# A change to a kernel

A Trainium2 kernel in raw Bass. Each change is traced through the code before it is run; then its result is given, and at the end why.

## The inputs

From the reference program:

~~~python
D_MODEL = 1024
BATCH = 1
SEQ = 256
DEPTH = 1
PLE_DIM = 256
D_POOL = 512
POOL_WINDOWS = (2, 4, 8, 16)
N_POOL_GROUPS = len(POOL_WINDOWS)
POOL_GROUP = D_POOL // N_POOL_GROUPS
D_ATTN = D_MODEL - D_POOL
N_HEADS = 8
HEAD_DIM = D_ATTN // N_HEADS
MOBA_BLOCK = 256
MOBA_TOPK = 3
Q_CHUNK = 32
NUM_BUCKETS = 32
MAX_DISTANCE = 128
D_FF = 2816
CONV_WIDTH = 3
EPS = 1e-6
D_IN = D_POOL + 3 * D_ATTN
DEPTH_2 = 2
N_MEM = 256
N_MIXERS = 3
HEAD_DIM_2 = 64
MIX_HEADS = 12
MIX_WIDTH = MIX_HEADS * HEAD_DIM_2
XA_HEADS = 4
XA_WIDTH = XA_HEADS * HEAD_DIM_2
OUT_IN = MIX_WIDTH + XA_WIDTH
ROPE_THETA = 500000.0
ROT_DIM = HEAD_DIM_2 // 4
LN_EPS = 1e-5
RMS_EPS = 1e-6
DEEPNORM_ALPHA = (2.0 * DEPTH_2) ** 0.25
DEEPNORM_BETA = (8.0 * DEPTH_2) ** -0.25
NSA_KV_HEADS = 4
NSA_GROUP = MIX_HEADS // NSA_KV_HEADS
NSA_KV_WIDTH = NSA_KV_HEADS * HEAD_DIM_2
CMP_LEN = 32
CMP_STRIDE = 16
CMP_HIDDEN = 128
SEL_BLOCK = 64
SEL_TOPK = 16
WINDOW = 512
NSA_QBLOCK = 32
MLA_Q_RANK = 256
def setup_inputs(seed=0):
    out = dict(first_inputs(seed))
    for name, value in second_inputs(seed + 1).items():
        if name != "x":
            out[name + "_2"] = value
    return out
def setup_inputs(seed=0):
    import zlib
    import numpy as np
    out = dict(_drawn_inputs(seed))
    spreads = {}
    factors = {'conv_b': 3.584,
     'nsa_cmp_pe_2': 6.227,
     'mla_q_norm_2': 8.0,
     'mla_kv_norm_2': 8.0,
     'moe_b_grp_2': 6.314,
     'moe_b_exp_2': 8.0}
    for name, (base, spread) in spreads.items():
        noise = np.random.default_rng([zlib.crc32(name.encode()), seed]).standard_normal(out[name].shape)
        drawn = base * np.exp(spread * noise) if base else spread * noise
        out[name] = __import__('jax').numpy.asarray(drawn.astype(out[name].dtype))
    for name, factor in factors.items():
        out[name] = (out[name] * factor).astype(out[name].dtype)
    return out
~~~

## The kernel

This version passes the check below. Parts that the changes do not touch are left out, as marked.

~~~python
from contextlib import ExitStack
import numpy as np
import concourse.bass as bass
from concourse import mybir
F32 = mybir.dt.float32
F32R = mybir.dt.float32r
I32 = mybir.dt.int32
ALU = mybir.AluOpType
ACT = mybir.ActivationFunctionType
AX = mybir.AxisListType
T, D = 256, 1024
KC = 8
# ... lines 13 to 16 left out
CAP = 64
NCMP = 15
TWO_PI_INV = float(np.float32(1.0 / (2.0 * np.pi)))
MAGIC = float(1.5 * 2.0 ** 23)
def two_pi_parts():
    parts, rest = [], 2.0 * np.pi
    for _ in range(4):
        m, e = np.frexp(rest)
        p = np.ldexp(np.floor(m * 512.0) / 512.0, e)
        parts.append(float(p))
        rest -= p
    return parts
def constants():
    ident = np.eye(128, dtype=np.float32)
# ... lines 31 to 55 left out
    row = np.broadcast_to(row, (128, row.size))
    return np.ascontiguousarray(np.concatenate(
        [ident, causal, np.ascontiguousarray(cok).reshape(128, 30), row, ident[::-1],
         (p < np.arange(128)[None, :]).astype(np.float32), np.ones((128, 128), np.float32),
         np.broadcast_to(np.arange(CAP, dtype=np.float32) - 1000.0, (128, CAP)),
         np.concatenate([np.eye(CAP)] * 2)], axis=1), np.float32), onehot
C_ID, C_MASK, C_COK, C_INV, C_CNT, C_RANK, C_FLIP, C_UP, C_ONE, C_IOTA = 0, 128, 384, 414, 438, 502, 506, 634, 762, 890
C_TWO = C_IOTA + CAP
C_ALL = C_TWO + CAP
class Queue:
# ... lines 66 to 68 left out
    def wait(self, *toks):
        for tok in toks:
            if tok is None:
                continue
            if isinstance(tok, list):
                self.wait(*tok)
                continue
            sem, n = tok
            if self.seen.get(sem.name, 0) < n:
                self.seen[sem.name] = n
                self.ops.append(("wait", sem, n))
    def do(self, fn, *toks, inc=True):
        self.wait(*toks)
        if self.serial and self.count:
            self.wait((self.sem, self.count))
        if not inc:
            self.ops.append(("op", fn, None, 0))
            return None
        self.count += 1
        self.ops.append(("op", fn, self.sem, 1))
        return (self.sem, self.count)
    def dma(self, fn, sem, *toks):
        self.wait(*toks)
        self.ops.append(("op", fn, sem, 16))
    def emit(self, eng, ops=None):
        for op in self.ops if ops is None else ops:
            if op[0] == "wait":
# ... lines 96 to 102 stand in the diff
            elif op[0] == "level":
                eng.drain()
                eng.sem_inc(self.sem, op[1])
            else:
                ins = op[1](eng)
                if op[2] is not None:
                    ins.then_inc(op[2], op[3])
class Place:
    made = []
    def __init__(self, ap):
        self.ap, self.free = ap, []
        Place.made.append(self)
class Slot:
    def __init__(self, ap, sems):
        self.ap, self.halves = ap, [Place(ap[:, 0:2048]), Place(ap[:, 2048:4096])]
# ... lines 118 to 122 left out
    free = property(None, give)
class Ring:
    def __init__(self, places):
        self.places, self.at = places, 0
    def take(self):
        p = self.places[self.at % len(self.places)]
        self.at += 1
        return p
def build(nc, ins, out, const, onehot, scratch):
    ctx = ExitStack()
    Place.made.clear()
    with ctx:
# ... lines 135 to 138 left out
        PE, V, S, G, SP = (Queue(sem(n)) for n in ("s_pe", "s_dve", "s_act", "s_pool", "s_sp"))
        G.serial = V.serial = S.serial = True
        banks = [Place(ctx.enter_context(nc.psum_tensor(f"ps{i}", [128, 512], F32))) for i in range(8)]
        work = Ring(banks[0:4])
# ... lines 143 to 145 left out
        for i in range(NSLOT):
            if i == NSLOT - 2:
                with ExitStack() as same:
                    cuts = Ring([Place([same.enter_context(nc.sbuf_tensor(f"{n}{j}", [128, 1024], F32R))
                                        for n in ("phi", "plo")]) for j in range(4)])
            slots.append(Slot(sb(f"w{i}", [128, 4096]), (sem(f"s_wa{i}"), sem(f"s_wb{i}"))))
        wring, mring = Ring(slots[:NSLOT - 2]), Ring(slots)
# ... lines 153 to 156 left out
        def fork(count, tok, short, long):
            queues = (PE, V, S, G, SP)
# ... lines 159 to 161 left out
            rings = (wring, mring, cuts, work, Lb, Pb, Tb)
            at = [r.at for r in rings]
            free = [list(p.free) for p in Place.made]
            n0, pre = [h.n for p in slots for h in p.halves], list(ahead)
            ends = []
            for path in (short, long):
                for q, (c, seen, _) in zip(queues, start):
# ... lines 169 to 171 left out
                for p, f in zip(Place.made, free):
# ... lines 173 to 181 left out
            for k, q in enumerate(queues):
                two = [e[0][k] for e in ends]
                q.count = max(c for c, _, _ in two) + 1
                if q is SP:
                    q.count -= 1
                else:
                    for c, _, ops in two:
# ... lines 189 to 192 left out
            for p in Place.made:
                p.free = list(join)
            return join
        def stream(*parts, halves=False):
            if ahead:
                return ahead.pop(0)
            sl = (mring if halves else wring).take()
            toks = []
            for h, (dst, src) in zip(sl.halves, parts):
                SP.dma(lambda e, d=dst(sl.ap), s=src: e.dma_start(d, s), h.sem,
# ... lines 203 to 215 left out
        hT = sb("hT", [128, KC, T])
# ... lines 217 to 239 left out
        ident = cst[:, C_ID:C_ID + 128]
# ... lines 241 to 248 left out
        def ar(n):
            a = arena[:, ar_at[0]:ar_at[0] + n]
            ar_at[0] += n
            assert ar_at[0] <= 12360
            return a
# ... lines 254 to 311 left out
        def gain(i, row, after=None):
            g = gains[i]
            G.dma(lambda e, a=g.ap, r=row: e.dma_start(a[:, :], r.partition_broadcast(128)), g.sem, g.free, after)
# ... lines 315 to 327 left out
        def evac(dst, src, tok, scale=None, eng=None):
            if eng is None:
                flip[0] ^= 1
                eng = "S" if flip[0] else "V"
            if eng == "S":
                if scale is None:
                    return S.do(lambda e: e.copy(dst, src), tok)
                return S.do(lambda e: e.mul(dst, src, scale), tok)
            if scale is None:
                return V.do(lambda e: e.tensor_copy(dst, src), tok)
            return V.do(lambda e: e.tensor_scalar(dst, src, scale, None, ALU.mult), tok)
        def evac2(dst, src, tok, scale=None):
# ... lines 340 to 412 left out
        def turn_row(t, src, dst, tok, eng=None):
# ... lines 414 to 468 left out
        def out_proj(pair, ltok, use, row):
# ... lines 470 to 473 left out
            for t in range(2):
                for j, (pc, k) in enumerate(pcs):
                    PE.wait(k)
                    for q in range(2):
                        d = three(bks[t].ap[:, :], [a[:, 2 * j + q, t * 128:t * 128 + 128] for a in pair],
                                  [a[:, q * 512:q * 512 + 512] for a in pc.ap], j == 0 and q == 0, j == 3 and q == 1,
                                  inc=q == 1)
# ... lines 481 to 523 left out
        def attention(jobs, ready, pair_out):
            n = len(jobs)
            for i in range(n + 3):
# ... lines 527 to 568 left out
                if 2 <= i <= n + 1:
# ... lines 570 to 573 left out
                    for o, (q, s) in enumerate(todo):
                        d = PE.do(lambda e, o=o, q=q, s=s, b=bk.ap, P=j["P"].ap: e.transpose(
                            b[:, o * 128:o * 128 + 128], P[:, q * 256 + s * 128:q * 256 + s * 128 + 128], ident),
                            inc=(o == len(todo) - 1))
# ... lines 578 to 582 left out
                if i >= 3:
# ... lines 584 to 591 left out
                    for o, (l, r) in enumerate(mm):
                        d = PE.do(lambda e, o=o, l=l, r=r, b=ob.ap, hp=hp, t=t, n=len(mm): e.matmul(
                            b[hp:hp + 64, t * 128:t * 128 + 128], l, r, start=(o == 0), stop=(o == n - 1)),
                            inc=(o == len(mm) - 1))
# ... lines 596 to 641 left out
        bk = work.take()
# ... lines 643 to 645 left out
        bk.free = [T_col]
# ... lines 647 to 654 left out
        for k in range(3):
            a1 = V.do(lambda e, k=k: e.tensor_scalar(ang[:, k, :], inv, posf[:, k:k + 1], None, ALU.mult), a0, T_cst)
# ... lines 657 to 671 left out
        def rope(x1, x2, k, lo, hi, heads, tmp, tok, p=128):
            n = hi - lo
            c, s = trig[0:p, 0, k, lo:hi], trig[0:p, 1, k, lo:hi]
            for _ in heads:
                c, s = c.unsqueeze(1), s.unsqueeze(1)
            c, s = c.broadcast_to([p, *heads, n]), s.broadcast_to([p, *heads, n])
            V.wait(tok, T_trig)
            V.do(lambda e: e.tensor_tensor(tmp[0], x1, c, ALU.mult))
            V.do(lambda e: e.tensor_tensor(tmp[1], x2, s, ALU.mult))
            V.do(lambda e: e.tensor_tensor(tmp[2], x1, s, ALU.mult))
            a = V.do(lambda e: e.tensor_tensor(tmp[3], x2, c, ALU.mult))
            V.do(lambda e: e.tensor_tensor(x1, tmp[0], tmp[1], ALU.subtract), a)
            return V.do(lambda e: e.tensor_tensor(x2, tmp[2], tmp[3], ALU.add))
        a = G.do(lambda e: e.memset(relx[32:33, :], 1.0))
        bk = work.take()
# ... lines 687 to 689 left out
        bk.free = [k]
# ... lines 691 to 697 left out
        bk = work.take()
        d = PE.do(lambda e, b=bk.ap: e.transpose(b[:, 0:32], pes[0:32, :], ident[0:32, 0:32]), bk.free)
        T_peT = V.do(lambda e, b=bk.ap: e.tensor_copy(peT, b[:, 0:32]), d)
        bk.free = [T_peT]
# ... lines 702 to 709 left out
        def keep(dst, key, scale=None):
# ... lines 711 to 746 left out
        for g in range(4):
            src, tok = uT[:, g, :], toks["u"]
            for s in range(g + 1):
                sh = 1 << s
                dst = (pA, pB)[s % 2]
# ... lines 752 to 820 left out
            def take(c, b, d, u=u, two=two):
                two.append((b, d, []))
                if c == 1:
                    conv(u, two)
                return two[c][2]
            feat3((hTr, yTr), T_h2, 512, lambda c, h: h * 256 + c * 128, take)
        bk = work.take()
# ... lines 828 to 832 left out
        bk.free = [T_pT]
# ... lines 834 to 854 left out
        for pc, _ in pcs:
# ... lines 856 to 870 left out
        sl.free = [d]
# ... lines 872 to 897 left out
        def turn_cols(src, c0, chunks, dst, tok, scale=None, step=128, eng=None):
            res = []
            for c in range(0, chunks, 2):
                bk = work.take()
                PE.wait(bk.free, tok)
                m = min(2, chunks - c)
                for q in range(2 * m):
                    cc, t = c + q // 2, q % 2
                    a = src[:, t, c0 + cc * step:c0 + cc * step + 128]
                    d = PE.do(lambda e, b=bk.ap, q=q, a=a: e.transpose(b[:, q * 128:q * 128 + 128], a, ident),
                              inc=(q == 2 * m - 1))
                k = evac(dst[:, c:c + m, :], bk.ap[:, 0:m * 256].rearrange("p (c t) -> p c t", c=m), d, scale, eng)
# ... lines 910 to 921 left out
        r2 = [sm(2) for _ in range(5)]
        pick = sm(32).rearrange("p (t g j) -> p t g j", t=2, g=4)
        gate = sm(32).rearrange("p (t n) -> p t n", t=2)
        rank = cst[:, C_RANK:C_RANK + 4].unsqueeze(1).broadcast_to([128, 2, 4])
        def bc(a, n=4):
            return a.unsqueeze(2).broadcast_to([128, 2, n])
        def first_max(dst, src, mx, tok):
# ... lines 929 to 932 left out
            return V.do(lambda e: e.tensor_tensor(dst, c4, bc(r2[4]), ALU.is_equal), a)
# ... lines 934 to 936 left out
        def moe(i, tok, after):
# ... lines 938 to 941 left out
            def unit(kind, ex):
                w = ins[{"g": "moe_w_gate_2", "u": "moe_w_up_2", "d": "moe_w_down_2"}[kind]][i, ex]
# ... lines 944 to 953 left out
            def weights(kind, ex):
                assert todo.pop(0) == (kind, ex)
                sl, wt = stream(*unit(kind, ex), halves=True)
                return sl, wt, wview(sl, 4, 1024) if kind == "d" else wview(sl, KC, 512)
            parts, dn, cut = [], {}, [0]
            def split(eng=V):
# ... lines 960 to 962 left out
                kind, j = "gu"[r // 4], r % 4
                cut[0] += 1
                if j == 0:
                    if kind == "u" and ex:
                        dn[ex - 1] = weights("d", ex - 1)
                    now[:] = weights(kind, ex)
                sl, wt, wv = now
# ... lines 970 to 973 left out
                a = S.do(lambda e: e.copy(hi[:, :, :], src), wt, pc.free)
                k = eng.do(lambda e: e.tensor_tensor(lo[:, :, :], src, hi[:, :, :].bitcast(F32), ALU.subtract), a, wt)
                if j % 2:
                    sl.halves[j // 2].free = [k]
                parts.append((pc, k))
            now = []
            lgT = Lb.take()
            for t in range(2):
                T_xT = turn_row(t, x, hT, tok[t], "SV"[t])
                bk = work.take()
                PE.wait(bk.free, T_xT, T_small)
                for k in range(KC):
                    d = PE.do(lambda e, b=bk.ap, t=t, k=k: e.matmul(
                        b[0:20, 0:128], wge[:, i, k, :], hT[:, k, t * 128:t * 128 + 128],
                        start=(k == 0), stop=(k == KC - 1)), inc=(k == KC - 1))
                kl = S.do(lambda e, b=bk.ap, t=t: e.copy(lgT.ap[0:20, t * 128:t * 128 + 128], b[0:20, 0:128]), d, lgT.free)
# ... lines 990 to 996 stand in the diff
                d = PE.do(lambda e, b=bk.ap, t=t: e.transpose(
                    b[:, t * 20:t * 20 + 20], lgT.ap[0:20, t * 128:t * 128 + 128], ident[0:20, 0:20]), inc=(t == 1))
            lgT.free = [d]
            a = V.do(lambda e, b=bk.ap: e.tensor_tensor(
                lg, b[:, 0:40].rearrange("p (t n) -> p t n", t=2),
                bge[:, i, :].unsqueeze(1).broadcast_to([128, 2, 20]), ALU.add), d)
            bk.free = [a]
            gmax, gs, m1, m2 = r2[0], r2[1], r2[2], r2[3]
            a = first_max(ohg, lg[:, :, 0:4], gmax, a)
            a = V.do(lambda e: e.tensor_tensor(
                pick, lg[:, :, 4:20].rearrange("p t (g j) -> p t g j", g=4),
                ohg.unsqueeze(3).broadcast_to([128, 2, 4, 4]), ALU.mult), a)
# ... lines 1009 to 1013 left out
            sel = V.do(lambda e: e.tensor_tensor(
                pick, ohg.unsqueeze(3).broadcast_to([128, 2, 4, 4]), oh1.unsqueeze(2).broadcast_to([128, 2, 4, 4]),
                ALU.mult), a)
            def gates():
# ... lines 1018 to 1027 left out
                return V.do(lambda e: e.tensor_tensor(
                    gate.rearrange("p t (g j) -> p t g j", g=4), ohg.unsqueeze(3).broadcast_to([128, 2, 4, 4]),
                    w4.unsqueeze(2).broadcast_to([128, 2, 4, 4]), ALU.mult))
            bk = work.take()
            up, one = cst[:, C_UP:C_UP + 128], cst[:, C_ONE:C_ONE + 128]
            PE.wait(bk.free, sel)
            for col, rows_, l, t, first, last in ((0, 128, up, 0, True, True), (16, 128, one, 0, True, False),
                                                  (16, 128, up, 1, False, True), (32, 1, one[:, 0:1], 0, True, False),
                                                  (32, 1, one[:, 0:1], 1, False, True)):
                d = PE.do(lambda e, b=bk.ap, c=col, r=rows_, l=l, t=t, f=first, z_=last: e.matmul(
                    b[0:r, c:c + 16], l, pick[:, t, :, :].rearrange("p g j -> p (g j)"), start=f, stop=z_), inc=last)
# ... lines 1039 to 1044 left out
            def short():
                todo[:] = order[1:]
                ur, yb = Ring(banks[0:2]), banks[2:4]
                P4 = hT[:, :, :].rearrange("p c t -> p (c t)").rearrange("p (t e s) -> p t e s", t=2, e=16)
                Pg4 = z[:, :, :].rearrange("p t (e s) -> p t e s", e=16)
                kP = []
                def places(e0, e1):
                    n = e1 - e0
                    for t in range(2):
                        io = cst[:, C_IOTA:C_IOTA + CAP].unsqueeze(1).broadcast_to([128, n, CAP])
                        pt = pos[:, t * 16 + e0:t * 16 + e1].unsqueeze(2).broadcast_to([128, n, CAP])
# ... lines 1056 to 1059 left out
                def gather(p, hf):
# ... lines 1061 to 1065 left out
                    for c in range(4):
                        for t in range(2):
                            d = PE.do(lambda e, b=bk.ap, c=c, t=t, kc=4 * hf + c: e.matmul(
                                b[:, c * 128:c * 128 + 128], x[:, t, kc * 128:kc * 128 + 128],
                                P4[:, t, 2 * p:2 * p + 2, :].rearrange("p e s -> p (e s)"),
                                start=(t == 0), stop=(t == 1)), inc=(c == 3 and t == 1))
                    def keep():
                        v = xg.ap.rearrange("p (e k h s) -> p h k e s", e=2, k=KC, h=2)
                        b4 = bk.ap[:, :].rearrange("p (c e s) -> p c e s", c=4, e=2)
                        part = [[v[:, h, 4 * hf:4 * hf + 4, ee, :] for h in range(2)] for ee in range(2)]
                        for ee, (hi, lo) in enumerate(part):
                            k = S.do(lambda e, hi=hi, ee=ee: e.copy(hi, b4[:, :, ee, :]), d, xg.free)
                        V.wait(k)
                        for ee, (hi, lo) in enumerate(part):
                            k = V.do(lambda e, hi=hi, lo=lo, ee=ee: e.tensor_tensor(
                                lo, b4[:, :, ee, :], hi.bitcast(F32), ALU.subtract))
# ... lines 1082 to 1084 left out
                def way_back(p):
                    bk, bt = ur.take(), bts.take()
                    PE.wait(bk.free, kG)
                    for t in range(2):
                        d = PE.do(lambda e, b=bk.ap, t=t: e.transpose(
                            b[:, t * 128:t * 128 + 128], Pg4[:, t, 2 * p:2 * p + 2, :].rearrange("p e s -> p (e s)"),
                            ident), inc=(t == 1))
# ... lines 1092 to 1140 left out
                for ex in range(16):
# ... lines 1142 to 1144 left out
                    for gv in range(2):
                        bk = ur.take()
                        PE.wait(bk.free)
                        for j in range(4):
                            pc, kp = parts.pop(0)
                            PE.wait(kp, kx[j // 2])
                            for q in range(2):
                                c0 = (ex % 2) * 1024 + (2 * j + q) * 128
                                for w in pc.ap:
                                    d = PE.do(lambda e, b=bk.ap, xg=xg.ap, c0=c0, w=w, q=q, f=(j == 0 and q == 0
                                              and w is pc.ap[0]), z_=(j == 3 and q == 1 and w is pc.ap[1]): e.matmul(
                                        b[:, :], xg[:, c0:c0 + 128], w[:, q, :], start=f, stop=z_),
                                        inc=(q == 1 and w is pc.ap[1]))
# ... lines 1158 to 1160 left out
                            if prev is not None:
                                for _ in range((0, 1, 1, 2, 2, 1, 1, 0)[4 * gv + j]):
                                    next(prev)
                        r = (Lb, Pb)[gv].take()
                        k = evac(r.ap[:, :], bk.ap[:, :], [d, *r.free], eng="S")
# ... lines 1166 to 1182 left out
                    for gv, (r, k) in enumerate(raw):
                        PE.wait(k)
                        for f in range(4):
                            d = PE.do(lambda e, b=bk.ap, o=(gv * 4 + f) * CAP, r=r.ap, f=f: e.matmul(
                                b[:, o:o + CAP], r[:, f * 128:f * 128 + 128], cst[:, C_TWO:C_TWO + CAP],
                                start=True, stop=True), inc=(f == 3))
# ... lines 1189 to 1191 left out
                    a = S.do(lambda e, b=bk.ap, t=tm.ap: e.activation(t, b[:, 0:4 * CAP], ACT.Silu), d, tm.free)
                    a = V.do(lambda e, b=bk.ap, t=tm.ap, h=hd.ap: e.tensor_tensor(
                        h, t, b[:, 4 * CAP:8 * CAP], ALU.mult), a, hd.free)
# ... lines 1195 to 1198 left out
                for _ in prev:
# ... lines 1200 to 1202 left out
            def long():
                todo[:] = order[1:]
                bk = work.take()
                PE.wait(bk.free, T_gates)
                for t in range(2):
                    d = PE.do(lambda e, b=bk.ap, t=t: e.transpose(
                        b[0:16, t * 128:t * 128 + 128], gate[:, t, :], ident), inc=(t == 1))
                T_gT = V.do(lambda e, b=bk.ap: e.tensor_copy(gT[0:16, :], b[0:16, 0:256]), d)
                bk.free = [T_gT]
                def down(ex, hd, toks_h, sl, wt, wv):
# ... lines 1213 to 1215 left out
                    for f in range(4):
                        for o in range(4):
                            t, hf = o // 2, o % 2
                            d = PE.do(lambda e, o=o, t=t, hf=hf, f=f, wv=wv, hd=hd.ap: e.matmul(
                                acc[o].ap[:, :], hd[:, f * 256 + t * 128:f * 256 + t * 128 + 128],
                                wv[:, f, hf * 512:hf * 512 + 512], start=(ex == 0 and f == 0),
                                stop=(ex == 15 and f == 3)), inc=(f == 3 and o == 3))
# ... lines 1223 to 1225 left out
                for ex in range(16):
                    hd = hds.take()
                    sg, gt_, wg = weights("g", ex) if ex else gate0
                    dw = weights("d", ex - 1) if ex else None
                    su, ut_, wu = weights("u", ex)
                    bk = work.take()
                    d = PE.do(lambda e, b=bk.ap, ex=ex: e.matmul(
                        b[:, 0:256], ident[0:16, ex:ex + 1].broadcast_to([16, 128]), gT[0:16, :],
                        start=True, stop=True), bk.free, T_gT)
                    gbc = gbcs.take()
                    kb = S.do(lambda e, b=bk.ap, g=gbc.ap: e.copy(g, b[:, 0:256]), d, gbc.free)
                    bk.free = [kb]
                    toks_h = []
                    for f in range(4):
                        bk = work.take()
                        PE.wait(bk.free, gt_, ut_)
                        for gv, wv in ((0, wg), (1, wu)):
                            for k in range(KC):
                                d = PE.do(lambda e, b=bk.ap, gv=gv, wv=wv, k=k, f=f: e.matmul(
                                    b[:, gv * 256:gv * 256 + 256], wv[:, k, f * 128:f * 128 + 128], hT[:, k, :],
                                    start=(k == 0), stop=(k == KC - 1)), inc=(gv == 1 and k == KC - 1))
                        tm = tms.take()
                        a = S.do(lambda e, b=bk.ap, t=tm.ap: e.activation(t, b[:, 0:256], ACT.Silu), d, tm.free)
                        a = V.do(lambda e, b=bk.ap, t=tm.ap: e.tensor_tensor(t, t, b[:, 256:512], ALU.mult), a)
                        bk.free = [a]
                        k = G.do(lambda e, t=tm.ap, g=gbc.ap, h=hd.ap, f=f: e.tensor_tensor(
                            h[:, f * 256:f * 256 + 256], t, g, ALU.mult), a, kb, hd.free)
# ... lines 1253 to 1259 stand in the diff
                down(*prev, *weights("d", 15))
                fetch([(u, False) for u in after])
            ends = fork(most_i, T_most, short, long)
            res = []
            for t in range(2):
                for hf in range(2):
                    acc[2 * t + hf].free = [add_stats(t, hf, acc[2 * t + hf].ap, ends)]
                res.append(ln_row(t, i, 1))
            if i == 0:
# ... lines 1269 to 1275 left out
        pj = ar(2 * NP).rearrange("p (t n) -> p t n", t=2)
        qT2 = ar(6 * T).rearrange("p (c t) -> p c t", c=6)
        xqT = ar(2 * T).rearrange("p (c t) -> p c t", c=2)
        ksT = ar(5 * T).rearrange("p (c t) -> p c t", c=5)
        kwT = ar(5 * T).rearrange("p (c t) -> p c t", c=5)
        kvf = ar(4 * T)
        kvX = [a[:, 0:5, :] for a in (hT, yT)]
# ... lines 1283 to 1285 left out
        tmp4 = [sm(96) for _ in range(4)]
        pv = []
        T_ar = T_x3
        for c in range(6):
            n = 512 if c < 5 else 36
            def keep_pj(t, b, tok, c=c, n=n):
                k = evac(pj[:, t, c * 512:c * 512 + n], b[:, 0:n], [tok, *T_ar])
# ... lines 1293 to 1296 left out
        for kv in range(2):
            X, done = kvX[kv], []
            done.append(G.do(lambda e, X=X: e.memset(X[:, 4, :], 0.0), pv))
            done.append(G.do(lambda e, X=X, kv=kv: e.tensor_copy(X[:, 4, 0:32:2], peT[:, kv * 16:kv * 16 + 16]), T_peT))
            for c in range(0, 5, 2):
                bk = work.take()
                PE.wait(bk.free, pv)
                m = min(2, 5 - c)
                for q in range(2 * m):
                    c0 = 704 + kv * 256 + (c + q // 2) * 64
                    d = PE.do(lambda e, b=bk.ap, q=q, c0=c0: e.transpose(
                        b[:, q * 128:q * 128 + 128], pj[:, q % 2, c0:c0 + 128], ident), inc=(q == 2 * m - 1))
                w = bk.ap[:, 0:m * 256].rearrange("p (c t) -> p c t", c=m)
                lo = 1 if c == 0 else 0
                k = S.do(lambda e, X=X, c=c, m=m, w=w, lo=lo: e.copy(X[0:64, c + lo - 1:c + m - 1, :], w[0:64, lo:m, :]), d)
                if c < 4:
                    k = S.do(lambda e, X=X, c=c, w=w: e.copy(X[64:128, c:c + 2, 0:T - 1], w[64:128, :, 1:T]))
                bk.free = [k]
                done.append(k)
            done.append(G.do(lambda e, X=X: e.memset(X[64:128, 0:4, T - 1:T], 0.0)))
            T_kc.append(done)
        for t in range(2):
            h12 = pj[:, t, 0:768].rearrange("p (h d) -> p h d", h=12)
            tq = [a.rearrange("p (h d) -> p h d", h=12) for a in tmp4]
            k = rope(h12[:, :, 0:8], h12[:, :, 8:16], t, 0, 8, [12], tq, [*pv, d])
            for b0 in (1280, 1792):
                h4 = pj[:, t, b0:b0 + 256].rearrange("p (h d) -> p h d", h=4)
                tk = [a[:, 0:32].rearrange("p (h d) -> p h d", h=4) for a in tmp4]
                k = rope(h4[:, :, 0:8], h4[:, :, 8:16], t, 0, 8, [4], tk, None)
# ... lines 1326 to 1329 left out
        kcp = ar(384)
        kcm = [kcp[:, 64:320].rearrange("p (h d) -> p h d", h=4), ar(256).rearrange("p (h d) -> p h d", h=4)]
        kcB = sm(180).rearrange("p (a c q n) -> p a c q n", a=2, c=3, q=2)
        T_zero = G.do(lambda e: e.memset(kcB, 0.0), T_ar)
        T_pad = [G.do(lambda e, a=a: e.memset(kcp[:, a:a + 64], 0.0), T_ar) for a in (0, 320)]
# ... lines 1335 to 1337 left out
        for kv in range(2):
            wv = sl.ap[:, kv * 2048:kv * 2048 + 2048].rearrange("p (c h) -> p c h", c=16)
            bk = work.take()
            PE.wait(wt, T_kc[kv], bk.free)
            for c in range(16):
                d = PE.do(lambda e, b=bk.ap, c=c, kv=kv, wv=wv: e.matmul(
                    b[:, 0:75].rearrange("p (h n) -> p h n", h=5), wv[:, c, :], kvX[kv][:, :, 2 * c:2 * c + 225:16],
                    start=(c == 0), stop=(c == 15)), inc=(c == 15))
            if kv == 1:
                sl.free = [d]
            S.do(lambda e, b=bk.ap, kv=kv: e.copy(hs[:, kv:kv + 1], b[:, 60:61]), d)
            a = S.do(lambda e, b=bk.ap, kv=kv: e.activation(hid[:, kv, :], b[:, 0:60], ACT.Silu, bias=hs[:, kv:kv + 1]))
            bk.free = [a]
            bk = work.take()
# ... lines 1352 to 1363 left out
        bk = work.take()
# ... lines 1365 to 1376 left out
        bk.free = [T_kcT]
        pc = [ar(180).rearrange("p (h n) -> p h n", h=12) for _ in range(2)]
        T_pc, T_ex, cms = [], [], [sm(48).rearrange("p (q h) -> p q h", q=4)] * 2
        for t in range(2):
            bk = work.take()
            PE.wait(bk.free, T_q, T_kcT)
            for c in range(6):
                d = PE.do(lambda e, b=bk.ap, c=c, t=t: e.matmul(
                    b[:, c * 30:c * 30 + 30], qT2[:, c, t * 128:t * 128 + 128],
                    kcB[:, c // 3, c % 3, :, :].rearrange("p q n -> p (q n)"), start=True, stop=True), inc=(c == 5))
            p3, cm = pc[t], cms[t]
            a = V.do(lambda e, b=bk.ap, p3=p3, t=t: e.scalar_tensor_tensor(
                p3, b[:, 0:180].rearrange("p (h n) -> p h n", h=12), -1.0,
                cbias[:, t, :].unsqueeze(1).broadcast_to([128, 12, NCMP]), ALU.mult, ALU.add), d, T_cb)
            bk.free = [a]
            a = V.do(lambda e, cm=cm, p3=p3: e.tensor_reduce(cm[:, 0, :], p3, AX.X, ALU.max), a)
            a = V.do(lambda e, cm=cm, p3=p3: e.tensor_tensor(
                p3, p3, cm[:, 0, :].unsqueeze(2).broadcast_to([128, 12, NCMP]), ALU.subtract), a)
# ... lines 1395 to 1398 left out
        T_xq = turn_cols(pj, 2340, 2, xqT, pv, -0.125, eng="S")
        for t in range(2):
            p3, cm = pc[t], cms[t]
            okb = cok[:, t, :].unsqueeze(1).broadcast_to([128, 12, NCMP])
# ... lines 1403 to 1408 left out
            a = V.do(lambda e, cm=cm, p3=p3: e.tensor_tensor(
                p3, p3, cm[:, 3, :].unsqueeze(2).broadcast_to([128, 12, NCMP]), ALU.mult), a)
            T_pc.append(a)
        for c in range(6):
            bk = work.take()
            PE.wait(bk.free, T_pc)
            for q in range(4):
                h, t = 2 * c + q // 2, q % 2
                d = PE.do(lambda e, b=bk.ap, q=q, h=h, t=t: e.transpose(
                    b[0:NCMP, q * 128:q * 128 + 128], pc[t][:, h, :], ident), inc=(q == 3))
            T_PcT = evac(PcT2[c][0:NCMP, :, :],
# ... lines 1420 to 1449 left out
        hds = Ring([Place(ar(1024)) for _ in range(2)])
        gbcs = Ring([Place(ar(256)) for _ in range(2)])
        tms = Ring([Place(ar(256)) for _ in range(3)])
        gT = ar(256)
        xgs = Ring([Place(a[:, :]) for a in xgr])
        pieces = Ring([Place(a) for a in zip(whr, wlr)])
        yes = Ring([Place(yT[:, 4 * i:4 * i + 4, :].rearrange("p c t -> p (c t)")) for i in range(2)])
        six = [Place(t.ap[:, h:h + 256]) for t in Tb.places for h in (0, 256)]
        bts, hds1, tms1 = Ring(six[0:3]), Ring(six[3:5]), Ring(six[5:6])
        w_m = ins["mla_w_in_2"][0]
        u_uq = (lambda a: a[:, 0:2304].rearrange("p (c n) -> p c n", c=2),
                ins["mla_w_uq_2"][0].rearrange("(c p) n -> p c n", p=128))
        u_ukv = (lambda a: a[:, 0:1536], ins["mla_w_ukv_2"][0])
        T_xb = moe(0, T_xa, [[cols(w_m, KC, 0, 512)], [cols(w_m, KC, 512, 160)], [cols(ins["w_out_2"][1], KC, 0, 512)]])
        T_y.clear()
        T_xT = turn(x, (hTr, yTr), T_xb)
        start([by_cols(w_m, 0, 512), by_cols(w_m, 512, 160)] + [by_cols(ins["w_out_2"][1], n0, 512) for n0 in (0, 512)])
        ar_at[0] = 0
        pm = ar(2 * 672).rearrange("p (t n) -> p t n", t=2)
# ... lines 1469 to 1475 stand in the diff
        kT3 = ar(12 * T).rearrange("p (h t) -> p h t", h=12)
        assert ar_at[0] <= 12360
        pv2 = []
        for n0, n in ((0, 512), (512, 160)):
            def keep_pm(t, b, tok, n0=n0, n=n):
                k = evac(pm[:, t, n0:n0 + n], b[:, 0:n], [tok, *T_xb])
                pv2.append(k)
                return k
            tok3((hTr, yTr), T_xT, n, keep_pm)
        sqm = sm(4).rearrange("p (n t) -> p n t", n=2)
# ... lines 1486 to 1488 left out
        for t in range(2):
            for n, (c0, w) in enumerate(((0, 256), (256, 128))):
                a = S.do(lambda e, t=t, n=n, c0=c0, w=w: e.activation(
                    jk.ap[:, 0:w], pm[:, t, c0:c0 + w], ACT.Square, accum_out=sqm[:, n, t:t + 1]), pv2)
        jk.free = [a]
        r0 = rsqrt(rsm[:, 0, :], sqm[:, 0, :], 1e-6, 1.0 / 256, a)
        r1 = rsqrt(rsm[:, 1, :], sqm[:, 1, :], 1e-6, 1.0 / 128, a)
        for t in range(2):
            V.do(lambda e, t=t: e.tensor_scalar(pm[:, t, 0:256], pm[:, t, 0:256], rsm[:, 0, t:t + 1], None, ALU.mult), r0)
            kn = V.do(lambda e, t=t: e.tensor_scalar(pm[:, t, 256:384], pm[:, t, 256:384], rsm[:, 1, t:t + 1], None,
                                                     ALU.mult), r1)
        tr = [tmp4[i][:, 0:16] for i in range(4)]
        for t in range(2):
            kr = rope(pm[:, t, 384:400], pm[:, t, 400:416], t, 8, 24, [], tr, pv2)
        T_xq2 = turn_cols(pm, 416, 2, xqT2, pv2, -0.125)
        T_cq = []
        bk = work.take()
        PE.wait(bk.free, kn)
        for q in range(4):
            d = PE.do(lambda e, b=bk.ap, q=q: e.transpose(
                b[:, q * 128:q * 128 + 128], pm[:, q % 2, (q // 2) * 128:(q // 2) * 128 + 128], ident), inc=(q == 3))
        for c in range(2):
            k = V.do(lambda e, b=bk.ap, c=c: e.tensor_scalar(
                cqT[:, c, :], b[:, c * 256:c * 256 + 256], colv[:, QN + c:QN + c + 1], None, ALU.mult), d)
        bk.free = [k]
        T_cq.append(k)
        bk = work.take()
        PE.wait(bk.free)
        for q in range(2):
            d = PE.do(lambda e, b=bk.ap, q=q: e.transpose(
                b[:, q * 128:q * 128 + 128], pm[:, q, 256:384], ident), inc=(q == 1))
        k = V.do(lambda e, b=bk.ap: e.tensor_scalar(
            ckT[:, 0, :], b[:, 0:256], colv[:, KN:KN + 1], None, ALU.mult), d)
        bk.free = [k]
        T_ck = [k]
        slq, qt_ = stream(u_uq)
# ... lines 1525 to 1576 stand in the diff
                        v=[[vm[:, s, h, :] for s in range(2)]])
        attention(pair_jobs(12, mla), T_q3, mix_out)
        cross(1, xqT2, T_xq2)
        T_xa = join(1)
        T_mixed = list(T_xa)
        T_fin = moe(1, T_xa, [])
        for t in range(2):
            SP.dma(lambda e, t=t: e.dma_start(out[0, t * 128:t * 128 + 128, :], x[:, t, :]), s_out, T_fin[t])
        SP.wait((s_out, 32))
        block = ctx.enter_context(nc.Block())
        @block.sync
        def _(e):
            SP.emit(e)
        @block.tensor
        def _(e):
            PE.emit(e)
        @block.vector
        def _(e):
            V.emit(e)
        @block.scalar
        def _(e):
            S.emit(e)
        @block.gpsimd
        def _(e):
            G.emit(e)
# ... lines 1602 to 1606 left out
def kernel(**inputs):
# ... lines 1608 to 1613 left out
    def give(name, a):
        arrays[name] = a
        return nc.dram_tensor(name, a.shape, _mybir.dt.from_np(a.dtype), kind="ExternalInput").ap()
# ... lines 1617 to 1620 left out
    scratch = nc.dram_tensor("bias_rows", (8, 384), F32, kind="Internal").ap()
    out = nc.dram_tensor("out", (1, T, D), F32, kind="ExternalOutput").ap()
# ... lines 1623 to 1625 left out
~~~

## The check

Each version is built for the chip and then run in the instruction-level simulator with its race detector on. The run must end, and the outputs must be finite and agree with the reference within bounds. A version can fail by a data race, a semaphore race, a deadlock, NaN or inf, wrong values, a read of memory that it has not written, or a refusal by the build. The simulator fills memory that was never written with NaN and refuses most reads of bytes that still belong to an earlier tile.

## Change 1, to the kernel above

~~~diff
--- before.py
+++ after.py
@@ -96,7 +96,7 @@
                 eng.wait_ge(op[1], op[2])
             elif op[0] == "branch":
                 n = eng.value_load(op[1], min_val=0, max_val=T)
-                with eng.If(n <= CAP):
+                with eng.If(n <= 10):
                     self.emit(eng, op[2])
                 with eng.Else():
                     self.emit(eng, op[3])
@@ -990,7 +990,7 @@
                 bk.free = [kl]
             for _ in range(4):
                 split(G)
-            gate0 = tuple(now)
+            gate0, cut0 = tuple(now), [k for _, k in parts]
             bk = work.take()
             PE.wait(bk.free, kl)
             for t in range(2):
@@ -1253,7 +1253,7 @@
                         tm.free = [k]
                         toks_h.append(k)
                     gbc.free = [k]
-                    sg.free = su.free = [d]
+                    sg.free = su.free = [d] if ex else [d, *cut0]
                     if prev is not None:
                         down(*prev, *dw)
                     prev = (ex, hd, toks_h)
@@ -1469,7 +1469,9 @@
         cqT = ar(2 * T).rearrange("p (c t) -> p c t", c=2)
         ckT = ar(T).rearrange("p (c t) -> p c t", c=1)
         xqT2 = ar(2 * T).rearrange("p (c t) -> p c t", c=2)
-        qks = [Place(ar(768).rearrange("p (t h d) -> p t h d", t=2, h=4)) for _ in range(2)]
+        hf_ = hT[:, :, :].rearrange("p c t -> p (c t)")
+        qks = [Ring([Place(a.rearrange("p (t h d) -> p t h d", t=2, h=4)) for a in (ar(768), hf_[:, k * 768:k * 768 + 768])])
+               for k in range(2)]
         trq = [ar(64).rearrange("p (h d) -> p h d", h=4) for _ in range(4)]
         vm = ar(2 * 768).rearrange("p (t h d) -> p t h d", t=2, h=12)
         qT3 = ar(12 * T).rearrange("p (h t) -> p h t", h=12)
@@ -1525,52 +1527,61 @@
         slk, kt_ = stream(u_ukv)
         wq_, wk_ = wview(slq, 2, 1152), slk.ap[:, 0:1536]
         T_q3 = []
+        def mla_project(piece, kind):
+            qk = qks[kind].take()
+            kt2 = []
+            for t in range(2):
+                bk = work.take()
+                if kind == 0:
+                    PE.wait(bk.free, qt_, T_cq)
+                    for k in range(2):
+                        d = PE.do(lambda e, b=bk.ap, k=k, t=t, p=piece: e.matmul(
+                            b[:, 0:384], cqT[:, k, t * 128:t * 128 + 128], wq_[:, k, p * 384:p * 384 + 384],
+                            start=(k == 0), stop=(k == 1)), inc=(k == 1))
+                    slq.free = [d]
+                    a = evac(qk.ap[:, t, :, :], bk.ap[:, 0:384].rearrange("p (h d) -> p h d", h=4), [d, *qk.free])
+                    bk.free = [a]
+                    a = rope(qk.ap[:, t, :, 64:80], qk.ap[:, t, :, 80:96], t, 8, 24, [4],
+                             trq, a)
+                    kt2.append(a)
+                else:
+                    d = PE.do(lambda e, b=bk.ap, t=t, p=piece: e.matmul(
+                        b[:, :], ckT[:, 0, t * 128:t * 128 + 128], wk_[:, p * 512:p * 512 + 512],
+                        start=True, stop=True), bk.free, kt_, T_ck)
+                    slk.free = [d]
+                    b4 = bk.ap[:, :].rearrange("p (h d) -> p h d", h=4)
+                    a1 = S.do(lambda e, b4=b4, t=t, qk=qk: e.copy(qk.ap[:, t, :, 0:64], b4[:, :, 0:64]), d, qk.free)
+                    a2 = S.do(lambda e, b4=b4, t=t, p=piece: e.copy(vm[:, t, 4 * p:4 * p + 4, :], b4[:, :, 64:128]))
+                    bk.free = [a2]
+                    a3 = G.do(lambda e, t=t, qk=qk: e.tensor_copy(
+                        qk.ap[:, t, :, 64:96], pm[:, t, 384:416].unsqueeze(1).broadcast_to([128, 4, 32])),
+                        kr, qk.free)
+                    kt2 += [a2, a3]
+                    T_q3.append(a2)
+            return qk, kt2
+        def mla_turn(piece, kind, qk, kt2):
+            dst = qT3 if kind == 0 else kT3
+            for hh in range(2):
+                bk = work.take()
+                PE.wait(bk.free, kt2)
+                for q in range(4):
+                    h, t = 2 * hh + q // 2, q % 2
+                    d = PE.do(lambda e, b=bk.ap, q=q, h=h, t=t, qk=qk: e.transpose(
+                        b[0:96, q * 128:q * 128 + 128], qk.ap[:, t, h, :], ident), inc=(q == 3))
+                h0 = 4 * piece + 2 * hh
+                a = evac(dst[0:96, h0:h0 + 2, :], bk.ap[0:96, :].rearrange("p (h t) -> p h t", h=2), d,
+                         -float(96.0 ** -0.5) if kind == 0 else None)
+                bk.free = [a]
+                T_q3.append(a)
+            qk.free = [d]
+        waiting = []
         for piece in range(3):
             for kind in range(2):
-                qk = qks[kind]
-                kt2 = []
-                for t in range(2):
-                    bk = work.take()
-                    if kind == 0:
-                        PE.wait(bk.free, qt_, T_cq)
-                        for k in range(2):
-                            d = PE.do(lambda e, b=bk.ap, k=k, t=t, p=piece: e.matmul(
-                                b[:, 0:384], cqT[:, k, t * 128:t * 128 + 128], wq_[:, k, p * 384:p * 384 + 384],
-                                start=(k == 0), stop=(k == 1)), inc=(k == 1))
-                        slq.free = [d]
-                        a = evac(qk.ap[:, t, :, :], bk.ap[:, 0:384].rearrange("p (h d) -> p h d", h=4), [d, *qk.free])
-                        bk.free = [a]
-                        a = rope(qk.ap[:, t, :, 64:80], qk.ap[:, t, :, 80:96], t, 8, 24, [4],
-                                 trq, a)
-                        kt2.append(a)
-                    else:
-                        d = PE.do(lambda e, b=bk.ap, t=t, p=piece: e.matmul(
-                            b[:, :], ckT[:, 0, t * 128:t * 128 + 128], wk_[:, p * 512:p * 512 + 512],
-                            start=True, stop=True), bk.free, kt_, T_ck)
-                        slk.free = [d]
-                        b4 = bk.ap[:, :].rearrange("p (h d) -> p h d", h=4)
-                        a1 = S.do(lambda e, b4=b4, t=t, qk=qk: e.copy(qk.ap[:, t, :, 0:64], b4[:, :, 0:64]), d, qk.free)
-                        a2 = S.do(lambda e, b4=b4, t=t, p=piece: e.copy(vm[:, t, 4 * p:4 * p + 4, :], b4[:, :, 64:128]))
-                        bk.free = [a2]
-                        a3 = G.do(lambda e, t=t, qk=qk: e.tensor_copy(
-                            qk.ap[:, t, :, 64:96], pm[:, t, 384:416].unsqueeze(1).broadcast_to([128, 4, 32])),
-                            kr, qk.free)
-                        kt2 += [a2, a3]
-                        T_q3.append(a2)
-                dst = qT3 if kind == 0 else kT3
-                for hh in range(2):
-                    bk = work.take()
-                    PE.wait(bk.free, kt2)
-                    for q in range(4):
-                        h, t = 2 * hh + q // 2, q % 2
-                        d = PE.do(lambda e, b=bk.ap, q=q, h=h, t=t, qk=qk: e.transpose(
-                            b[0:96, q * 128:q * 128 + 128], qk.ap[:, t, h, :], ident), inc=(q == 3))
-                    h0 = 4 * piece + 2 * hh
-                    a = evac(dst[0:96, h0:h0 + 2, :], bk.ap[0:96, :].rearrange("p (h t) -> p h t", h=2), d,
-                             -float(96.0 ** -0.5) if kind == 0 else None)
-                    bk.free = [a]
-                    T_q3.append(a)
-                qk.free = [d]
+                waiting.append((piece, kind, *mla_project(piece, kind)))
+                if len(waiting) > 2:
+                    mla_turn(*waiting.pop(0))
+        for w in waiting:
+            mla_turn(*w)
         def mla(h, t):
             mk, w = msk(t)
             return dict(S=[(qT3[0:96, h, t * 128:t * 128 + 128], kT3[0:96, h, 0:w], w, mk, None)],
~~~

### Trace

**Step 1. The diff, hunk by hunk.**
- `Queue.emit`: the branch threshold goes from `CAP` (64) to 10. It selects which of two op lists runs on each engine.
- `moe`: `cut0` holds the four tokens in `parts` after the four `split(G)` calls.
- `long`: the slots of expert 0 get `[d, *cut0]` as free list instead of `[d]`.
- `qks`: two Places become two Rings of two Places. The second of each lies in `hT`, columns 0:768 and 768:1536.
- The MLA loop: the projection and the transposes become `mla_project` and `mla_turn`. The turns run two entries late through `waiting`. Banks come from `work`, and `trq` and `pm` are shared.

**Step 2. Which branch runs?**
`most_i` is evidently the largest expert count, though the lines that form it are left out. With 256 tokens over 16 experts, even one expert per token gives a largest count of at least 16. Two per token gives at least 32. So `n <= 10` is false and `long` runs in both layers. `n` is loaded per engine from one stored value, and the comparison is the same on every engine. A smaller threshold only narrows the use of `short`, whose capacity of 64 places is not at risk.

**Step 3. Does `long` compute the full result?**
It transposes `gate` into `gT`. For each ex from 0 to 15 it forms gate and up into one bank (columns 0:256 and 256:512). Those two accumulation groups run one after the other for each f: 8 matmuls with `start` at k=0, then 8 more.
The second `start` clears bits after the first group has ended, and the first group's data stays.
`down` starts at `ex == 0 and f == 0` and stops at ex 15, f 3, in each of four `acc` banks. Each output fills 512 columns of its own bank, so no other group clears its bits.
The operands of the gate and up matmuls are `hT` and the weight slots. `hT` is still as `turn_row` wrote it, because the P matrices are written only in `short`.

**Step 4. Slot reuse in `long`.**
Before the fork, `split(G)` runs four times on gate0. S copies `src` into `hi`, then G subtracts, reading `src` again. `sl.halves[j // 2].free = [k]` records the G reads for j=1 and j=3.
In `long`, `sg.free = ... [d]` would overwrite these, and the next DMA into that slot would wait only on PE. Is that closed? For ex=0 the list is `[d, *cut0]`, with four G tokens. Each G op waited on its S copy through `a`, so both readers are covered.
At this point `parts` holds exactly four entries, since it is created empty in `moe`. For ex≥1 no split runs in `long`, so `[d]` suffices. `d` is the last matmul of f=3, and matmuls complete in order. `su` gets the extra waits too, harmlessly. The tokens predate the fork, so their numbers are valid on both paths.

**Step 5. Joining after `long`.**
The queue counts are levelled with `eng.drain()` and `sem_inc`. A drain waits for an idle engine, as the Trainium skill's page on PSUM says of a standalone barrier, so the increment is a completion signal. The lines that match DMA counts between the paths are left out. The diff adds no DMA or op to either path, only waits.

**Step 6. Arena buffers in `moe(1)`.**
`hds`, `gbcs`, `tms` and `gT` may overlie `qT3` and `kT3`. Does a write in `long` precede an attention read? The writes to `gT`, `gbc` and `tm` each wait for a PE token issued after attention. The G write to `hd` waits on V, which waited on PE. Matmuls are in order, so the attention operands have been read.

**Step 7. Space and form of `qks`.**
`hT` is 8×256 = 2048 columns; the slices end at 768 and 1536. 768 = 2×4×96 matches the rearrange. The arena still gives two pieces of 768, so later offsets are unchanged. In the long matmuls `hT` pairs with the slot views and in the router with `wge`, and `qk` needs the same pairing with `ident`. DMA is not involved. S, V and G all may write SBUF.

**Step 8. Earlier users of `hT`.**
`tok3((hTr, yTr), ...)` reads the transposed x with PE. The definition of `hTr` is left out; the worst case is that it aliases `hT`. The new Places have empty `free`. First use is at piece 1.
- Kind 0: `evac` waits on `d`, a matmul issued after all of `tok3`, so those reads are complete.
- Kind 1, S: `a1` waits on a similar `d`.
- Kind 1, G: `a3` waits on `kr`. `kr` comes from `rope(..., pv2)`, and `pv2` holds every `keep_pm` evacuation. Each of those waited for its PE group, so the G write is ordered too.

**Step 9. The loop by hand.**
- project(0,0) takes the arena place, and so does project(0,1).
- project(1,0) takes hT 0:768. Length 3, so turn(0,0) runs and sets `qk.free`.
- project(1,1) takes hT 768:1536, then turn(0,1).
- project(2,0) takes the first arena place again. Its `free` is turn(0,0)'s `d`, and `evac` waits on it. Then turn(1,0).
- project(2,1) takes the second arena place. `a1` and `a3` wait on turn(0,1)'s `d`. Then turn(1,1).
- The tail runs turn(2,0) and turn(2,1). Each entry is turned once.

**Step 10. Data into the turns.**
Kind 0 `kt2` has two rope results, each after its evac. V is serial, so the last add covers the subtract. Kind 1 has `a2` and `a3` for both t, and S is serial, so `a2` covers `a1`. The four `trq` buffers are used by V alone, serially. Lambdas bind `qk`, `b`, `p`, `t` and `k` as defaults; `wq_`, `wk_`, `pm` and `vm` are not rebound in the printed code.

**Step 11. Banks and deadlock.**
A `work` bank returns after four takes. Its `bk.free` was set by an evac already emitted, for instance `bk.free = [a2]`. Could PE wait on a turn that comes later? Every wait names a token emitted earlier in program order, and no cycle forms. `slq.free` and `slk.free` end with the last projection's `d`, before any later stream.

**Step 12. After the loop.**
If `mix_out` writes into `hTr`, the attention starts after `T_q3`. That list holds the evacuation of every turn, including the last, so every transpose that reads `hT` has ended. All of `qT3`, `kT3` and `vm` is covered by the same list.

**Step 13. Weighing.**
No fault follows from the printed lines. The riskiest new access is the G write `a3` into `hT` with an empty free list, closed by `kr` through `pv2`. Next is the gate0 slot refill in `long`, closed by `[d, *cut0]`. What remains is that `long` now runs and parts of `fork` are left out. The forecast is a pass.

Verdict before the run: it passes the check (chance of passing: 83 in 100).

### Result

The version passed the check.

## Why change 1 passed

A near version failed with a data race:

~~~text
RaceCondition: Single-core race (core 0)
WRITE(w0) without proper synchronization with prior op READ(w0) which is Pool instruction #101, but this WRITE is only synchronized with Pool instructions through #98. The current op is SDMA packets on HWDGE queue of SP (qSPDynamicHW) engines 0,1,2,3,4,5,6,7,8,9,10,11,12,13,14,15 (#78 on engine 0).
Prior Instruction I-18003 :  PL TensorTensor wait:S[s_pool]>=78 out=[dt.float32r@wlr0_set:[[1024, 128], [1, 1024]]] in=[dt.float32@w0_set:[[4096, 128], [1, 1024]], dt.float32@whr0_set:[[1024, 128], [1, 1024]]] op=AluOpType.subtract  update:S[s_pool]++1
[cut]
~~~

From that version to this one (the hunks that bear on the fault; 2 others are left out):

~~~diff
--- before.py
+++ after.py
@@ -991,5 +991,5 @@
             for _ in range(4):
                 split(G)
-            gate0 = tuple(now)
+            gate0, cut0 = tuple(now), [k for _, k in parts]
             bk = work.take()
             PE.wait(bk.free, kl)
@@ -1254,5 +1254,5 @@
                         toks_h.append(k)
                     gbc.free = [k]
-                    sg.free = su.free = [d]
+                    sg.free = su.free = [d] if ex else [d, *cut0]
                     if prev is not None:
                         down(*prev, *dw)
~~~

The easiest place to break is the refill of the slot that held expert 0's gate weights. A pool-queue `split(G)` reads that slot four times before the fork: `e.tensor_tensor(lo[:, :, :], src, hi[:, :, :].bitcast(F32), ALU.subtract)`. Inside `long` PE also reads it. Assigning `[d]` alone leaves the next DMA into the slot waiting for the last matmul, which depends on the weights and on other tokens, but not on the splits. The pool queue may then still be reading.

The near version did exactly that. Its message names an SDMA write to `w0` against a Pool TensorTensor that reads `w0_set` and `whr0_set` and writes `wlr0_set`. The write was ordered only through Pool instruction #98, while the reader was #101. That instruction is the split's subtract.

The passing version has `cut0 = ... [k for _, k in parts]` and `sg.free = su.free = [d] if ex else [d, *cut0]`, so SP waits for the four pool tokens too. Each subtract waited for its S copy through `a`, which covers that reader as well. The deciding rule comes from the code and the message: a refill issued by SP must wait for every compute engine's reads of the slot. The Trainium skill's DMA page adds that such a wait sits on the issuing sequencer.

With 256 tokens and 16 experts the largest count cannot be 10 or less, so `long` is the path taken.

The trace in hindsight. The forecast was right. Step 4 decided it: it asked whether the G reads were lost when `[d]` replaced the halves' tokens, and closed that with `[d, *cut0]`, which the near run confirms. Step 2's counts recompute: 256/16 = 16 and 512/16 = 32, both above 10. Step 13 ranked the write `a3` into `hT` above the gate0 refill; the near run shows the refill was the live risk.

Steps 2, 5 and 8 rested partly on left-out lines (`most_i`, the `fork` bookkeeping, `tok3` and `hTr`). The pass settles them for the simulated run only; the `short` path of this version and the chip were not run.

To carry over. When a branch or a changed threshold makes another path free a buffer, list every engine that read the buffer before the branch and check that the new free list covers each one's reads, by its own token or by that of an op that waited for them, not only the last matmul's.
